# A change to a kernel

A Trainium2 kernel in Tile for eight cores. Each change is traced through the code before it is run; then its result is given, and at the end why.

## The inputs

From the reference program:

~~~python
D_MODEL = 2048
BATCH = 1
SEQ = 256
DEPTH = 1
PLE_DIM = 256
D_CONV = D_MODEL // 2
CONV_K = 3
D_REC = D_MODEL // 2
HG_HEAD_DIM = 128
HG_HEADS = D_REC // HG_HEAD_DIM
HG_VDIM = D_REC // HG_HEADS
CHUNK = 64
EPS = 1e-6
LB_FLOOR = 1e-30
IN_SPLITS = [D_CONV, D_CONV, D_CONV, D_CONV,
             D_REC, D_REC, D_REC, D_REC,
             D_MODEL, D_MODEL]
IN_COLS = sum(IN_SPLITS)
kernel_name = "hybrid_shortconv_hgrn2_gated_merge"
_drawn_inputs = setup_float32
def setup_float32(seed: int = 0) -> dict:
    key = jax.random.key(0)
    ks = jax.random.split(key, 16)
    f32 = jnp.float32
    nrm = lambda k, shp: jax.random.normal(k, shp, f32)
    return {
        "x": nrm(ks[0], (BATCH, SEQ, D_MODEL)),
        "p": nrm(ks[1], (DEPTH, BATCH, SEQ, PLE_DIM)),
        "norm_mix_g": 1.0 + 0.02 * nrm(ks[2], (DEPTH, D_MODEL)),
        "w_in": nrm(ks[3], (DEPTH, D_MODEL, IN_COLS)) * D_MODEL ** -0.5,
        "conv_w": nrm(ks[4], (DEPTH, CONV_K, D_CONV)) * CONV_K ** -0.5,
        "lb_param": 0.1 * nrm(ks[5], (DEPTH, D_REC)),
        "hg_norm_g": 1.0 + 0.02 * nrm(ks[6], (DEPTH, D_REC)),
        "w_a_out": nrm(ks[7], (DEPTH, D_CONV, D_MODEL)) * D_CONV ** -0.5,
        "w_b_out": nrm(ks[8], (DEPTH, D_REC, D_MODEL)) * D_REC ** -0.5,
        "w_o": nrm(ks[9], (DEPTH, D_MODEL, D_MODEL)) * D_MODEL ** -0.5,
        "ple_norm_g": 1.0 + 0.02 * nrm(ks[10], (DEPTH, D_MODEL)),
        "w_ple_gate": nrm(ks[11], (DEPTH, D_MODEL, D_MODEL)) * D_MODEL ** -0.5,
        "w_ple_proj": nrm(ks[12], (DEPTH, PLE_DIM, D_MODEL)) * PLE_DIM ** -0.5,
        "final_norm_g": 1.0 + 0.02 * nrm(ks[13], (D_MODEL,)),
    }
def setup_float32(seed=0):
    import zlib
    import numpy as np
    out = dict(_drawn_inputs(seed))
    spreads = {}
    factors = {'norm_mix_g': 4.066,
     'hg_norm_g': 64.0,
     'ple_norm_g': 64.0,
     'final_norm_g': 7.689,
     'p': 8.0,
     'w_ple_gate': 8.0,
     'w_ple_proj': 8.0}
    for name, (base, spread) in spreads.items():
        noise = np.random.default_rng([zlib.crc32(name.encode()), seed]).standard_normal(out[name].shape)
        drawn = base * np.exp(spread * noise) if base else spread * noise
        out[name] = __import__('jax').numpy.asarray(drawn.astype(out[name].dtype))
    for name, factor in factors.items():
        out[name] = (out[name] * factor).astype(out[name].dtype)
    return out
def setup_inputs():
    return {k: jnp.asarray(v).astype(jnp.bfloat16) for k, v in setup_float32(0).items()}
~~~

## The kernel

This version passes the check below.

~~~python
import ml_dtypes
import numpy as np
import concourse.bass as bass
from concourse import mybir
from concourse.kernels.custom_comms.operand import DstId, remote_transfer
from concourse.libnrt import PhysicalAddress, get_dma_mask_from_physical, logical_to_physical_core_id
FULL = ("core_a", "core_b", "hbm")
BF = mybir.dt.bfloat16
F32 = mybir.dt.float32
U8 = mybir.dt.uint8
ACTF = mybir.ActivationFunctionType
ALU = mybir.AluOpType
EPS = 1e-6
LEVELS = (0, 1, 2, 4, 8, 16, 32, 64)
def input_shard_spec():
    cols = (None, None, FULL)
    return {
        "w_a_out": cols,
        "w_b_out": cols,
        "w_o": cols,
        "w_ple_gate": cols,
        "w_ple_proj": cols,
        "conv_w": cols,
        "hg_norm_g": (None, FULL),
        "ple_norm_g": (None, FULL),
        "final_norm_g": (FULL,),
    }
def _constants():
    s = np.arange(128)[:, None]
    t = np.arange(128)[None, :]
    masks = []
    for b in LEVELS:
        if b == 0:
            mk = s == t
        else:
            mk = (s // (2 * b) == t // (2 * b)) & ((s // b) % 2 == 0) & ((t // b) % 2 == 1)
        masks.append(mk)
    return np.stack(masks, axis=1).astype(np.uint8)
def _engines(src, dst, taken, n):
    free = get_dma_mask_from_physical(src, dst) & ~taken
    mine = [e for e in range(16) if free >> e & 1][:n]
    assert len(mine) == n
    return sum(1 << e for e in mine)
def kernel(tc, ins, outs):
    nc = tc.nc
    out = outs[0]
    V, S, G, T, SP = nc.vector, nc.scalar, nc.gpsimd, nc.tensor, nc.sync
    masks_d = nc.inline_tensor(_constants().reshape(128, -1), name="hg_masks")
    ident_d = nc.inline_tensor(np.eye(128).astype(ml_dtypes.bfloat16), name="ident_bf")
    identf_d = nc.inline_tensor(np.eye(128).astype(np.float32), name="ident_f32")
    pid = SP.partition_id()
    with (
        tc.sbuf_pool(name="w", bufs=1) as wp,
        tc.sbuf_pool(name="act", bufs=1) as ap,
        tc.sbuf_pool(name="tmp", bufs=2) as tp,
        tc.psum_pool(name="ps", bufs=4) as pp,
    ):
        ya_all = ap.tile([128, 8, 256], BF, name="ya_all")
        yb_all = ap.tile([128, 8, 256], BF, name="yb_all")
        m_all = [ap.tile([128, 8, 2, 128], BF, name=f"m_all{h}") for h in range(2)]
        z_all = [ap.tile([128, 8, 2, 128], BF, name=f"z_all{h}") for h in range(2)]
        s_all = [ap.tile([128, 8, 1], F32, name=f"s_all{h}") for h in range(2)]
        o_all = [ap.tile([128, 8, 258], BF, name=f"o_all{h}") for h in range(2)]
        L = [ap.tile([128, 2, 256], F32, name=f"L{i}") for i in range(4)]
        shared = [*L, ya_all, yb_all, *m_all, *z_all, *s_all, *o_all]
        x0 = ins["x"][0]
        xtm = ap.tile([128, 2, 2048], BF, name="xtm")
        xv = x0.rearrange("(h p) d -> p h d", p=128)
        ident = wp.tile([128, 128], BF, name="ident")
        identf = wp.tile([128, 128], F32, name="identf")
        masks = wp.tile([128, len(LEVELS), 128], U8, name="masks")
        rows = ap.tile([32, 128], BF, name="rows")
        V.memset(rows[:], 0.0)
        S.dma_start(out=ident[:], in_=ident_d[:, :])
        S.dma_start(out=rows[0:16, :], in_=ins["norm_mix_g"][0].rearrange("(a p) -> a p", p=128))
        S.dma_start(out=rows[16:19, :], in_=ins["conv_w"][0])
        S.dma_start(out=rows[19:20, :], in_=ins["hg_norm_g"][:, :])
        S.dma_start(out=rows[20:22, :], in_=ins["ple_norm_g"][0].rearrange("(a p) -> a p", p=128))
        wiv = ins["w_in"][0].rearrange("(a p) n -> p a n", p=128)
        def wtile():
            return wp.tile([128, 8, 256], BF, name="wt", tag="wt", bufs=4)
        def pair_cols(s0, s1):
            return pid * 128 + (pid % 2) * ((s1 - s0) * 1024 - 128) + s0 * 1024
        phases = [pair_cols(4, 5), pair_cols(6, 7), pair_cols(0, 2), pair_cols(1, 3), pid * 256 + 8192, pid * 256 + 10240]
        wt = []
        def load_phase(ph, parts=1):
            for a in range(2):
                t = wtile()
                n = 8 // parts
                for j in range(parts):
                    SP.dma_start(out=t[:, j * n:(j + 1) * n, :],
                                 in_=wiv[:, 8 * a + j * n:8 * a + (j + 1) * n, bass.ds(phases[ph], 256)])
                wt.append(t)
        t0, t1 = wtile(), wtile()
        wt += [t0, t1]
        for c in range(4):
            SP.dma_start(out=xtm[:, :, c * 512:(c + 1) * 512], in_=xv[:, :, c * 512:(c + 1) * 512])
            t = wt[c // 2]
            SP.dma_start(out=t[:, (c % 2) * 4:(c % 2) * 4 + 4, :],
                         in_=wiv[:, 4 * c:4 * c + 4, bass.ds(phases[0], 256)])
        S.dma_start(out=identf[:], in_=identf_d[:, :])
        load_phase(1)
        S.dma_start(out=masks[:].rearrange("p l t -> p (l t)"), in_=masks_d[:, :])
        for ph in range(2, 6):
            load_phase(ph)
        xown = ap.tile([128, 2, 256], BF, name="xown")
        SP.dma_start(out=xown[:], in_=xv[:, :, bass.ds(pid * 256, 256)])
        w_a, w_b = wtile(), wtile()
        SP.dma_start(out=w_a[:], in_=ins["w_a_out"][0].rearrange("(a p) n -> p a n", p=128))
        SP.dma_start(out=w_b[:], in_=ins["w_b_out"][0].rearrange("(a p) n -> p a n", p=128))
        pt = ap.tile([128, 2, 256], BF, name="pt")
        SP.dma_start(out=pt[:], in_=ins["p"][0, 0].rearrange("(h p) d -> p h d", p=128))
        w_pr = wp.tile([128, 2, 256], BF, name="w_pr")
        SP.dma_start(out=w_pr[:], in_=ins["w_ple_proj"][0].rearrange("(a p) n -> p a n", p=128))
        g3 = wp.tile([128, 256], BF, name="g3")
        SP.dma_start(out=g3[:], in_=ins["final_norm_g"][:].partition_broadcast(128))
        w_o = wp.tile([128, 16, 256], BF, name="w_o")
        w_g = wp.tile([128, 16, 256], BF, name="w_g")
        def load_late(dst, src):
            v = ins[src][0].rearrange("(a p) n -> p a n", p=128)
            G.memset(dst[0:1, 0:16:8, 0:1], 0.0)
            for a in range(2):
                SP.dma_start(out=dst[:, a * 8:a * 8 + 8, :], in_=v[:, a * 8:a * 8 + 8, :])
        mhalf = wp.tile([128, 2], F32, name="mhalf")
        V.memset(mhalf[:], -0.5)
        ones_b = wp.tile([128, 128], BF, name="ones_b")
        V.memset(ones_b[:], 1.0)
        AT = ap.tile([128, 3, 128], BF, name="AT")
        V.memset(AT[:], 0.0)
        cu = ap.tile([128, 258], F32, name="cu")
        V.memset(cu[:, 0:2], 0.0)
        qbs = [ap.tile([128, 256], BF, name=f"qb{i}") for i in range(2)]
        kbs = [ap.tile([128, 256], BF, name=f"kb{i}") for i in range(2)]
        for t in (*qbs, *kbs):
            V.memset(t[:], 0.0)
        def psum(shape, dt=F32, tag="ps", bufs=4):
            return pp.tile(shape, dt, name=tag, tag=tag, bufs=bufs)
        with tc.collective(
            replica_groups=[list(range(8))], shared_outs=[t[:] for t in shared], sems=14
        ) as cc:
            sems = list(cc.sems)
            def gather(dst, src, pattern):
                sem = sems.pop(0)
                inc = cc.remote_dma_broadcast_einops(dst, src, remote_sem=sem, repeat=pattern)
                cc.wait_inc(sem, inc, acquire=[dst])
            def swap(dst, src):
                sem = sems.pop(0)
                for arm in tc.SwitchCoreId([mybir.EngineType.Pool], n=128):
                    r = arm.logical % 8
                    taken, ts = 0, []
                    for d in range(2):
                        ph = logical_to_physical_core_id(arm.logical - r % 2 + d, 0, trn_type="TRN2")
                        pa = PhysicalAddress.from_phys(ph)
                        mask = _engines(arm.pa.phys, ph, taken, 8)
                        taken |= mask
                        ts.append(remote_transfer(dst_ids=[DstId(rid=pa.rid, pnc=pa.pnc)], dma_engine_mask=mask,
                                                  remote_sem=sem.sem, src=src[:, d, :], dst=dst[:, r % 2, :]))
                    cc.remote_dma_fused(ts)
                cc.wait_inc(sem, 16, acquire=[dst])
            def rsqrt_mean(r, total, n):
                w = r.shape[1]
                V.tensor_scalar(r[:], total, 1.0 / n, EPS, ALU.mult, ALU.add)
                G.tensor_tensor(r[:], r[:], mhalf[:, 0:w], ALU.pow)
            def token_bcast(r, dst):
                for h in range(2):
                    T.matmul(dst[:, h * 128:(h + 1) * 128], r[:, h:h + 1].to_broadcast([128, 128]), identf[:],
                             start=True, stop=True)
            gp = psum([128, 32], BF, tag="tr", bufs=2)
            T.transpose(gp[:, 0:32], rows[:], ident[0:32, 0:32])
            gcol = wp.tile([128, 22], F32, name="gcol")
            V.tensor_copy(gcol[:], gp[:, 0:22])
            gbf = wp.tile([128, 16], BF, name="gbf")
            V.tensor_copy(gbf[:], gp[:, 0:16])
            xT = ap.tile([128, 16, 256], BF, name="xT")
            sqp = ap.tile([128, 2, 4], F32, name="sqp")
            def proj_part(ps, w, k0, k1, off):
                for k in range(k0, k1):
                    for d in range(2):
                        T.matmul(ps[d][:], w[:, k - off, d * 128:(d + 1) * 128], xT[:, k, :],
                                 start=(k == 0), stop=(k == 15))
            def x_chunk(c):
                for h in range(2):
                    junk = tp.tile([128, 512], BF, name="junk")
                    S.activation(junk[:], xtm[:, h, c * 512:(c + 1) * 512], ACTF.Square,
                                 accum_out=sqp[:, h, c:c + 1])
                tps = psum([128, 4, 256], BF, tag="tr", bufs=2)
                for kk in range(4):
                    for h in range(2):
                        T.transpose(tps[:, kk, h * 128:(h + 1) * 128],
                                    xtm[:, h, (4 * c + kk) * 128:(4 * c + kk + 1) * 128], ident[:])
                V.tensor_tensor(xT[:, 4 * c:4 * c + 4, :], tps[:],
                                gbf[:, 4 * c:4 * c + 4].unsqueeze(2).to_broadcast([128, 4, 256]), ALU.mult)
            ps = [psum([128, 256]) for _ in range(2)]
            x_chunk(0)
            for c in range(4):
                if c < 3:
                    x_chunk(c + 1)
                proj_part(ps, wt[c // 2], 4 * c, 4 * c + 4, (c // 2) * 8)
            r1 = ap.tile([128, 2], F32, name="r1")
            V.tensor_reduce(r1[:], sqp[:], mybir.AxisListType.X, ALU.add)
            rsqrt_mean(r1, r1[:], 2048)
            rps = psum([128, 256], F32, tag="tr", bufs=2)
            token_bcast(r1, rps)
            rbc = ap.tile([128, 256], F32, name="rbc")
            V.tensor_copy(rbc[:], rps[:])
            def f32t(name):
                return ap.tile([128, 256], F32, name=name)
            def scaled(ps, dst):
                V.tensor_tensor(dst, ps[:], rbc[:], ALU.mult)
            def pair_out(ps, i):
                u = tp.tile([128, 2, 256], F32, name="u")
                for d in range(2):
                    scaled(ps[d], u[:, d, :])
                swap(L[i][:], u)
            pair_out(ps, 0)
            Q, K, f, sq = f32t("Q"), f32t("K"), f32t("f"), f32t("sq")
            def level_mm(b):
                i = LEVELS.index(b) if b < 128 else len(LEVELS)
                qb, kb = qbs[i % 2], kbs[i % 2]
                if b == 0:
                    S.copy(qb[:], Q[:])
                    S.copy(kb[:], K[:])
                else:
                    def half(t, w):
                        return t[:].rearrange("p (n two b) -> p n two b", two=2, b=b)[:, :, w, :]
                    S.copy(half(qb, 1), half(Q, 1))
                    S.copy(half(kb, 0), half(K, 0))
                lp = psum([128, 2, 128], F32, tag="lv", bufs=2)
                yield
                if b < 128:
                    for tl in range(2):
                        sl = slice(tl * 128, tl * 128 + 128)
                        T.matmul(lp[:, tl, :], kb[:, sl], qb[:, sl], start=True, stop=True)
                    mk = masks[:, i, :].unsqueeze(1).to_broadcast([128, 2, 128])
                    V.copy_predicated(AT[:, 0:3:2, :], mk, lp[:])
                else:
                    T.matmul(lp[:, 0, :], kb[:, 0:128], qb[:, 128:256], start=True, stop=True)
                    V.tensor_copy(AT[:, 1, :], lp[:, 0, :])
            def hgrn():
                S.activation(f[:], L[0][:, 1, :], ACTF.Sigmoid)
                S.activation(sq[:], L[0][:, 0, :], ACTF.Sigmoid)
                S.activation(K[:], L[0][:, 1, :], ACTF.Sigmoid, scale=-1.0)
                V.tensor_tensor(Q[:], L[0][:, 0, :], sq[:], ALU.mult)
                V.tensor_scalar(f[:], f[:], 1e-30, None, ALU.add)
                pend = level_mm(0)
                next(pend)
                V.tensor_tensor(Q[:], Q[:], f[:], ALU.mult)
                Tb = f
                b = 1
                while True:
                    nxt = level_mm(b)
                    next(nxt)
                    if b < 128:
                        n = 128 // b
                        q4 = Q[:].rearrange("p (n two b) -> p n two b", two=2, b=b)
                        k4 = K[:].rearrange("p (n two b) -> p n two b", two=2, b=b)
                        tv = Tb[:].rearrange("p (n two) -> p n two", two=2)
                        V.tensor_tensor(q4[:, :, 1, :], q4[:, :, 1, :],
                                        tv[:, :, 0].unsqueeze(2).to_broadcast([128, n, b]), ALU.mult)
                        V.tensor_tensor(k4[:, :, 0, :], k4[:, :, 0, :],
                                        tv[:, :, 1].unsqueeze(2).to_broadcast([128, n, b]), ALU.mult)
                        if b < 64:
                            T2 = ap.tile([128, n], F32, name=f"T{2 * b}")
                            V.tensor_tensor(T2[:], tv[:, :, 0], tv[:, :, 1], ALU.mult)
                            Tb = T2
                    yield
                    for _ in pend:
                        pass
                    pend = nxt
                    if b == 128:
                        break
                    b *= 2
                yield
                for _ in pend:
                    pass
            hg = hgrn()
            def step(n=1):
                for _ in range(n):
                    next(hg, None)
            def phase(ph, steps):
                ps = [psum([128, 256]) for _ in range(2)]
                for c in range(4):
                    proj_part(ps, wt[2 * ph + c // 2], 4 * c, 4 * c + 4, (c // 2) * 8)
                    step(steps[c])
                return ps
            pair_out(phase(1, (0, 0, 0, 1)), 1)
            ps = phase(2, (1, 1, 1, 1))
            og = L[1][:, 1, :]
            vT = ap.tile([128, 256], BF, name="vT")
            S.copy(vT[:], L[1][:, 0, :])
            sog = f32t("sog")
            S.activation(sog[:], og, ACTF.Sigmoid)
            pair_out(ps, 2)
            vps = psum([128, 2, 128], BF, tag="tr", bufs=2)
            for h in range(2):
                T.transpose(vps[:, h, :], vT[:, h * 128:(h + 1) * 128], ident[:])
            vv = ap.tile([128, 2, 128], BF, name="vv")
            V.tensor_copy(vv[:], vps[:])
            V.scalar_tensor_tensor(sog[:], sog[:], gcol[:, 19:20], og, ALU.mult, ALU.mult)
            pair_out(phase(3, (1, 1, 1, 1)), 3)
            V.tensor_tensor(cu[:, 2:258], L[2][:, 0, :], L[2][:, 1, :], ALU.mult)
            cv = f32t("cv")
            V.tensor_scalar(cv[:], cu[:, 2:258], gcol[:, 18:19], None, ALU.mult)
            V.scalar_tensor_tensor(cv[:], cu[:, 1:257], gcol[:, 17:18], cv[:], ALU.mult, ALU.add)
            V.scalar_tensor_tensor(cv[:], cu[:, 0:256], gcol[:, 16:17], cv[:], ALU.mult, ALU.add)
            sg = ap.tile([128, 2, 2, 256], F32, name="sg")
            sza = f32t("sza")
            ya = ap.tile([128, 256], BF, name="ya")
            ps = phase(4, (1, 1, 1, 1))
            V.tensor_tensor(cv[:], cv[:], L[3][:, 0, :], ALU.mult)
            S.activation(sza[:], L[3][:, 1, :], ACTF.Sigmoid)
            V.tensor_tensor(sza[:], sza[:], L[3][:, 1, :], ALU.mult)
            V.tensor_tensor(ya[:], cv[:], sza[:], ALU.mult)
            gather(ya_all[:], ya[:], "R p t -> S p R t")
            load_late(w_o, "w_o")
            for c in range(2):
                scaled(ps[c], sg[:, 0, c, :])
            step(20)
            ops = psum([128, 256], F32, tag="lv", bufs=2)
            T.matmul(ops[:], vv[:, 0, :], AT[:, 0:2, :].rearrange("p a t -> p (a t)"), start=True, stop=False)
            T.matmul(ops[:, 128:256], vv[:, 1, :], AT[:, 2, :], start=False, stop=True)
            osq = ap.tile([128, 256], BF, name="osq")
            S.activation(osq[:], ops[:], ACTF.Square)
            ps = [psum([128, 256]) for _ in range(2)]
            proj_part(ps, wt[10], 0, 4, 0)
            sps = psum([128, 2], F32, tag="tr", bufs=2)
            for h in range(2):
                T.matmul(sps[:, h:h + 1], osq[:, h * 128:(h + 1) * 128], ones_b[:, 0:1], start=True, stop=True)
            ro = ap.tile([128, 2], F32, name="ro")
            rsqrt_mean(ro, sps[:], 128)
            proj_part(ps, wt[10], 4, 8, 0)
            proj_part(ps, wt[11], 8, 10, 8)
            bps = psum([128, 256], F32, tag="tr", bufs=2)
            token_bcast(ro, bps)
            rst = f32t("rst")
            V.tensor_tensor(rst[:], bps[:], sog[:], ALU.mult)
            yb = ap.tile([128, 256], BF, name="yb")
            V.tensor_tensor(yb[:], ops[:], rst[:], ALU.mult)
            gather(yb_all[:], yb[:], "R p t -> S p R t")
            load_late(w_g, "w_ple_gate")
            proj_part(ps, wt[11], 10, 16, 8)
            for c in range(2):
                S.activation(sg[:, 0, c, :], sg[:, 0, c, :], ACTF.Sigmoid)
            for c in range(2):
                scaled(ps[c], sg[:, 1, c, :])
                S.activation(sg[:, 1, c, :], sg[:, 1, c, :], ACTF.Sigmoid)
            xTo = ap.tile([128, 2, 256], F32, name="xTo")
            xps = psum([128, 2, 256], BF, tag="tr", bufs=2)
            pps = psum([128, 2, 256], BF, tag="tr", bufs=2)
            for c in range(2):
                for h in range(2):
                    T.transpose(xps[:, c, h * 128:(h + 1) * 128], xown[:, h, c * 128:(c + 1) * 128], ident[:])
                    T.transpose(pps[:, c, h * 128:(h + 1) * 128], pt[:, h, c * 128:(c + 1) * 128], ident[:])
            V.tensor_copy(xTo[:], xps[:])
            xTg = ap.tile([128, 2, 256], F32, name="xTg")
            for c in range(2):
                V.tensor_scalar(xTg[:, c, :], xTo[:, c, :], gcol[:, 20 + c:21 + c], None, ALU.mult)
            pT = ap.tile([128, 2, 256], BF, name="pT")
            V.tensor_copy(pT[:], pps[:])
            pj = ap.tile([128, 2, 256], F32, name="pj")
            for h in range(2):
                ps = psum([128, 256])
                for c in range(2):
                    T.matmul(ps[:], pT[:, c, h * 128:(h + 1) * 128], w_pr[:, c, :], start=(c == 0), stop=(c == 1))
                S.copy(pj[:, h, :], ps[:])
            for h in range(2):
                ts = slice(h * 128, h * 128 + 128)
                pa = psum([128, 2, 128])
                for c in range(2):
                    for k in range(8):
                        T.matmul(pa[:, c, :], w_a[:, k, c * 128:(c + 1) * 128], ya_all[:, k, ts],
                                 start=(k == 0), stop=(k == 7))
                pb = psum([128, 2, 128])
                for c in range(2):
                    for k in range(8):
                        T.matmul(pb[:, c, :], w_b[:, k, c * 128:(c + 1) * 128], yb_all[:, k, ts],
                                 start=(k == 0), stop=(k == 7))
                ma = tp.tile([128, 2, 128], F32, name="ma")
                V.tensor_tensor(ma[:], pa[:], sg[:, 0, :, ts], ALU.mult)
                mb = tp.tile([128, 2, 128], F32, name="mb")
                V.tensor_tensor(mb[:], pb[:], sg[:, 1, :, ts], ALU.mult)
                m = tp.tile([128, 2, 128], BF, name="m")
                V.tensor_tensor(m[:], ma[:], mb[:], ALU.add)
                gather(m_all[h][:], m[:], "R p c t -> S p R c t")
            x2t = ap.tile([128, 2, 256], F32, name="x2t")
            for h in range(2):
                ts = slice(h * 128, h * 128 + 128)
                ps = psum([128, 2, 128])
                for c in range(2):
                    for k in range(16):
                        T.matmul(ps[:, c, :], w_o[:, k, c * 128:(c + 1) * 128], m_all[h][:, k // 2, k % 2, :],
                                 start=(k == 0), stop=(k == 15))
                z = tp.tile([128, 2, 128], BF, name="z")
                for c in range(2):
                    V.scalar_tensor_tensor(z[:, c, :], ps[:, c, :], gcol[:, 20 + c:21 + c], xTg[:, c, ts],
                                           ALU.mult, ALU.add)
                gather(z_all[h][:], z[:], "R p c t -> S p R c t")
                x2 = tp.tile([128, 2, 128], F32, name="x2")
                V.tensor_tensor(x2[:], ps[:], xTo[:, :, ts], ALU.add)
                xt = psum([128, 2, 128], F32, tag="tr", bufs=2)
                for c in range(2):
                    T.transpose(xt[:, c, :], x2[:, c, :], identf[:])
                V.tensor_copy(x2t[:, h, :], xt[:].rearrange("p c t -> p (c t)"))
                s2 = tp.tile([128, 1], F32, name="s2")
                j2 = tp.tile([128, 256], BF, name="j2")
                S.activation(j2[:], xt[:].rearrange("p c t -> p (c t)"), ACTF.Square, accum_out=s2[:])
                gather(s_all[h][:], s2[:], "R p o -> S p R o")
            for h in range(2):
                r2 = tp.tile([128, 1], F32, name="r2")
                V.tensor_reduce(r2[:], s_all[h][:].rearrange("p r o -> p o r"), mybir.AxisListType.X, ALU.add)
                rsqrt_mean(r2, r2[:], 2048)
                ps = psum([128, 256])
                for k in range(16):
                    T.matmul(ps[:], z_all[h][:, k // 2, k % 2, :], w_g[:, k, :], start=(k == 0), stop=(k == 15))
                gt = tp.tile([128, 256], F32, name="gt")
                S.activation(gt[:], ps[:], ACTF.Sigmoid, scale=r2[:])
                V.tensor_tensor(gt[:], gt[:], pj[:, h, :], ALU.mult)
                x3 = tp.tile([128, 256], F32, name="x3")
                V.tensor_tensor(x3[:], gt[:], x2t[:, h, :], ALU.add)
                z3 = tp.tile([128, 258], BF, name="z3")
                V.tensor_tensor(z3[:, 0:256], x3[:], g3[:], ALU.mult)
                j3 = tp.tile([128, 256], BF, name="j2")
                s3 = tp.tile([128, 1], F32, name="s2")
                S.activation(j3[:], x3[:], ACTF.Square, accum_out=s3[:])
                V.tensor_copy(z3[:, 256:257], s3[:])
                V.tensor_tensor(z3[:, 257:258], s3[:], z3[:, 256:257], ALU.subtract)
                gather(o_all[h][:], z3[:], "R p d -> S p R d")
            for h in range(2):
                r3 = tp.tile([128, 1], F32, name="r3")
                V.tensor_reduce(r3[:], o_all[h][:, :, 256:258], mybir.AxisListType.XY, ALU.add)
                rsqrt_mean(r3, r3[:], 2048)
                of = tp.tile([128, 8, 256], BF, name="of")
                V.tensor_scalar(of[:], o_all[h][:, :, 0:256], r3[:], None, ALU.mult)
                SP.dma_start(out=out[0, h * 128:(h + 1) * 128, :], in_=of[:].rearrange("p r d -> p (r d)"))
~~~

## The check

Each version is built for the chip and then run in the instruction-level simulator with its race detector on. The run must end, and the outputs must be finite and agree with the reference within bounds. A version can fail by a data race, a semaphore race, a deadlock, NaN or inf, wrong values, a read of memory that it has not written, or a refusal by the build. The simulator fills memory that was never written with NaN and refuses most reads of bytes that still belong to an earlier tile. Tile gives a tile its slot at its first write; tiles of one tag take their slots in the order in which the code first writes them, while other ready work may be reordered; a deadlock over slots is found when the kernel is built. The race detector takes semaphore waits and drains, with what follows from them, as order. Queue order serves between TensorE's matmuls and transposes, except in the row-tile case below; on another engine it does not order a compute instruction's write after an earlier compute instruction's read, whatever the distance. It also counts as data races, when nothing orders them, two engines on one PSUM bank and 32-partition quadrant, reads included; two matmuls from different row tiles of one tiling mode into one bank and quadrant; and two Pool instructions in which different Q7 cores both read or both write the same 16 partitions, the cores being counted from each operand's start partition. A wait on an engine's compute instruction covers its earlier compute instructions. Most reads of SBUF or PSUM bytes last written under another tensor's name are refused, padding included.

## Change 1, to the kernel above

~~~diff
--- before.py
+++ after.py
@@ -57,25 +57,31 @@
     ):
         ya_all = ap.tile([128, 8, 256], BF, name="ya_all")
         yb_all = ap.tile([128, 8, 256], BF, name="yb_all")
-        m_all = [ap.tile([128, 8, 2, 128], BF, name=f"m_all{h}") for h in range(2)]
+        m_all = [ap.tile([128, 8, 2, 64], BF, name=f"m_all{h}") for h in range(4)]
         z_all = [ap.tile([128, 8, 2, 128], BF, name=f"z_all{h}") for h in range(2)]
         s_all = [ap.tile([128, 8, 1], F32, name=f"s_all{h}") for h in range(2)]
-        o_all = [ap.tile([128, 8, 258], BF, name=f"o_all{h}") for h in range(2)]
+        o_all = [ap.tile([128, 8, 256], BF, name=f"o_all{h}") for h in range(2)]
+        t_all = [ap.tile([128, 8, 1], F32, name=f"t_all{h}") for h in range(2)]
         L = [ap.tile([128, 2, 256], F32, name=f"L{i}") for i in range(4)]
-        shared = [*L, ya_all, yb_all, *m_all, *z_all, *s_all, *o_all]
+        shared = [*L, ya_all, yb_all, *m_all, *z_all, *s_all, *o_all, *t_all]
         x0 = ins["x"][0]
         xtm = ap.tile([128, 2, 2048], BF, name="xtm")
         xv = x0.rearrange("(h p) d -> p h d", p=128)
         ident = wp.tile([128, 128], BF, name="ident")
         identf = wp.tile([128, 128], F32, name="identf")
         masks = wp.tile([128, len(LEVELS), 128], U8, name="masks")
+        grow = ap.tile([16, 128], BF, name="grow")
+        S.dma_start(out=grow[:], in_=ins["norm_mix_g"][0].rearrange("(a p) -> a p", p=128))
+        S.dma_start(out=ident[:], in_=ident_d[:, :])
+        for h in range(2):
+            G.memset(o_all[h][:], 0.0)
+            G.memset(t_all[h][:], 0.0)
+        warm = ap.tile([128, 256], BF, name="warm")
+        V.memset(warm[:], 0.0)
+        wact = ap.tile([128, 1], F32, name="wact")
+        S.activation(wact[:], warm[:, 0:1], ACTF.Sigmoid)
         rows = ap.tile([32, 128], BF, name="rows")
         V.memset(rows[:], 0.0)
-        S.dma_start(out=ident[:], in_=ident_d[:, :])
-        S.dma_start(out=rows[0:16, :], in_=ins["norm_mix_g"][0].rearrange("(a p) -> a p", p=128))
-        S.dma_start(out=rows[16:19, :], in_=ins["conv_w"][0])
-        S.dma_start(out=rows[19:20, :], in_=ins["hg_norm_g"][:, :])
-        S.dma_start(out=rows[20:22, :], in_=ins["ple_norm_g"][0].rearrange("(a p) -> a p", p=128))
         wiv = ins["w_in"][0].rearrange("(a p) n -> p a n", p=128)
         def wtile():
             return wp.tile([128, 8, 256], BF, name="wt", tag="wt", bufs=4)
@@ -98,28 +104,26 @@
             t = wt[c // 2]
             SP.dma_start(out=t[:, (c % 2) * 4:(c % 2) * 4 + 4, :],
                          in_=wiv[:, 4 * c:4 * c + 4, bass.ds(phases[0], 256)])
-        S.dma_start(out=identf[:], in_=identf_d[:, :])
+        SP.dma_start(out=identf[:], in_=identf_d[:, :])
         load_phase(1)
-        S.dma_start(out=masks[:].rearrange("p l t -> p (l t)"), in_=masks_d[:, :])
-        for ph in range(2, 6):
-            load_phase(ph)
+        SP.dma_start(out=rows[0:3, :], in_=ins["conv_w"][0])
+        SP.dma_start(out=rows[3:4, :], in_=ins["hg_norm_g"][:, :])
+        SP.dma_start(out=rows[4:6, :], in_=ins["ple_norm_g"][0].rearrange("(a p) -> a p", p=128))
+        SP.dma_start(out=masks[:].rearrange("p l t -> p (l t)"), in_=masks_d[:, :])
+        pt = ap.tile([128, 2, 256], BF, name="pt")
+        w_pr = wp.tile([128, 2, 256], BF, name="w_pr")
+        g3 = wp.tile([128, 256], BF, name="g3")
         xown = ap.tile([128, 2, 256], BF, name="xown")
-        SP.dma_start(out=xown[:], in_=xv[:, :, bass.ds(pid * 256, 256)])
-        w_a, w_b = wtile(), wtile()
-        SP.dma_start(out=w_a[:], in_=ins["w_a_out"][0].rearrange("(a p) n -> p a n", p=128))
-        SP.dma_start(out=w_b[:], in_=ins["w_b_out"][0].rearrange("(a p) n -> p a n", p=128))
-        pt = ap.tile([128, 2, 256], BF, name="pt")
-        SP.dma_start(out=pt[:], in_=ins["p"][0, 0].rearrange("(h p) d -> p h d", p=128))
-        w_pr = wp.tile([128, 2, 256], BF, name="w_pr")
-        SP.dma_start(out=w_pr[:], in_=ins["w_ple_proj"][0].rearrange("(a p) n -> p a n", p=128))
-        g3 = wp.tile([128, 256], BF, name="g3")
-        SP.dma_start(out=g3[:], in_=ins["final_norm_g"][:].partition_broadcast(128))
+        w_a = wp.tile([128, 8, 256], BF, name="w_a")
+        w_b = wp.tile([128, 8, 256], BF, name="w_b")
         w_o = wp.tile([128, 16, 256], BF, name="w_o")
         w_g = wp.tile([128, 16, 256], BF, name="w_g")
-        def load_late(dst, src):
+        def after(dst, src):
+            V.tensor_copy(dst, src)
+        def load_late(dst, src, gate, nk):
             v = ins[src][0].rearrange("(a p) n -> p a n", p=128)
-            G.memset(dst[0:1, 0:16:8, 0:1], 0.0)
-            for a in range(2):
+            for a in range(nk):
+                after(dst[0:1, a * 8, 0:1], gate)
                 SP.dma_start(out=dst[:, a * 8:a * 8 + 8, :], in_=v[:, a * 8:a * 8 + 8, :])
         mhalf = wp.tile([128, 2], F32, name="mhalf")
         V.memset(mhalf[:], -0.5)
@@ -136,7 +140,7 @@
         def psum(shape, dt=F32, tag="ps", bufs=4):
             return pp.tile(shape, dt, name=tag, tag=tag, bufs=bufs)
         with tc.collective(
-            replica_groups=[list(range(8))], shared_outs=[t[:] for t in shared], sems=14
+            replica_groups=[list(range(8))], shared_outs=[t[:] for t in shared], sems=20
         ) as cc:
             sems = list(cc.sems)
             def gather(dst, src, pattern):
@@ -165,10 +169,26 @@
                 for h in range(2):
                     T.matmul(dst[:, h * 128:(h + 1) * 128], r[:, h:h + 1].to_broadcast([128, 128]), identf[:],
                              start=True, stop=True)
-            gp = psum([128, 32], BF, tag="tr", bufs=2)
-            T.transpose(gp[:, 0:32], rows[:], ident[0:32, 0:32])
-            gcol = wp.tile([128, 22], F32, name="gcol")
-            V.tensor_copy(gcol[:], gp[:, 0:22])
+            def to_root(h, z, st):
+                sem = sems.pop(0)
+                for arm in tc.SwitchCoreId([mybir.EngineType.Pool], n=128):
+                    r = arm.logical % 8
+                    ph = logical_to_physical_core_id(arm.logical - r, 0, trn_type="TRN2")
+                    pa = PhysicalAddress.from_phys(ph)
+                    m0 = _engines(arm.pa.phys, ph, 0, 7)
+                    m1 = _engines(arm.pa.phys, ph, m0, 1)
+                    dst = [DstId(rid=pa.rid, pnc=pa.pnc)]
+                    cc.remote_dma_fused([
+                        remote_transfer(dst_ids=dst, dma_engine_mask=m0, remote_sem=sem.sem, src=z[:], dst=o_all[h][:, r, :]),
+                        remote_transfer(dst_ids=dst, dma_engine_mask=m1, remote_sem=sem.sem, src=st[:], dst=t_all[h][:, r, :]),
+                    ])
+                    if r == 0:
+                        cc.wait_inc(sem, 64, acquire=[o_all[h][:], t_all[h][:]])
+            wps = psum([128, 256], F32, tag="lv", bufs=2)
+            for _ in range(11):
+                T.matmul(wps[:], warm[:, 0:128], warm[:], start=True, stop=True)
+            gp = psum([128, 16], BF, tag="tr", bufs=2)
+            T.transpose(gp[:, 0:16], grow[:], ident[0:16, 0:16])
             gbf = wp.tile([128, 16], BF, name="gbf")
             V.tensor_copy(gbf[:], gp[:, 0:16])
             xT = ap.tile([128, 16, 256], BF, name="xT")
@@ -212,7 +232,25 @@
                 for d in range(2):
                     scaled(ps[d], u[:, d, :])
                 swap(L[i][:], u)
-            pair_out(ps, 0)
+                return u
+            u0 = pair_out(ps, 0)
+            rp = psum([128, 32], BF, tag="tr", bufs=2)
+            T.transpose(rp[:, 0:32], rows[:], ident[0:32, 0:32])
+            gcol = wp.tile([128, 6], F32, name="gcol")
+            V.tensor_copy(gcol[:], rp[:, 0:6])
+            t4 = wtile()
+            after(t4[0:1, 0, 0:1], u0[0:1, 1, 0:1])
+            wt.append(t4)
+            SP.dma_start(out=t4[:], in_=wiv[:, 0:8, bass.ds(phases[2], 256)])
+            t5 = wtile()
+            wt.append(t5)
+            SP.dma_start(out=t5[:], in_=wiv[:, 8:16, bass.ds(phases[2], 256)])
+            for ph in range(3, 6):
+                load_phase(ph)
+            SP.dma_start(out=xown[:], in_=xv[:, :, bass.ds(pid * 256, 256)])
+            SP.dma_start(out=pt[:], in_=ins["p"][0, 0].rearrange("(h p) d -> p h d", p=128))
+            SP.dma_start(out=w_pr[:], in_=ins["w_ple_proj"][0].rearrange("(a p) n -> p a n", p=128))
+            SP.dma_start(out=g3[:], in_=ins["final_norm_g"][:].partition_broadcast(128))
             Q, K, f, sq = f32t("Q"), f32t("K"), f32t("f"), f32t("sq")
             def level_mm(b):
                 i = LEVELS.index(b) if b < 128 else len(LEVELS)
@@ -296,13 +334,13 @@
                 T.transpose(vps[:, h, :], vT[:, h * 128:(h + 1) * 128], ident[:])
             vv = ap.tile([128, 2, 128], BF, name="vv")
             V.tensor_copy(vv[:], vps[:])
-            V.scalar_tensor_tensor(sog[:], sog[:], gcol[:, 19:20], og, ALU.mult, ALU.mult)
+            V.scalar_tensor_tensor(sog[:], sog[:], gcol[:, 3:4], og, ALU.mult, ALU.mult)
             pair_out(phase(3, (1, 1, 1, 1)), 3)
             V.tensor_tensor(cu[:, 2:258], L[2][:, 0, :], L[2][:, 1, :], ALU.mult)
             cv = f32t("cv")
-            V.tensor_scalar(cv[:], cu[:, 2:258], gcol[:, 18:19], None, ALU.mult)
-            V.scalar_tensor_tensor(cv[:], cu[:, 1:257], gcol[:, 17:18], cv[:], ALU.mult, ALU.add)
-            V.scalar_tensor_tensor(cv[:], cu[:, 0:256], gcol[:, 16:17], cv[:], ALU.mult, ALU.add)
+            V.tensor_scalar(cv[:], cu[:, 2:258], gcol[:, 2:3], None, ALU.mult)
+            V.scalar_tensor_tensor(cv[:], cu[:, 1:257], gcol[:, 1:2], cv[:], ALU.mult, ALU.add)
+            V.scalar_tensor_tensor(cv[:], cu[:, 0:256], gcol[:, 0:1], cv[:], ALU.mult, ALU.add)
             sg = ap.tile([128, 2, 2, 256], F32, name="sg")
             sza = f32t("sza")
             ya = ap.tile([128, 256], BF, name="ya")
@@ -312,7 +350,8 @@
             V.tensor_tensor(sza[:], sza[:], L[3][:, 1, :], ALU.mult)
             V.tensor_tensor(ya[:], cv[:], sza[:], ALU.mult)
             gather(ya_all[:], ya[:], "R p t -> S p R t")
-            load_late(w_o, "w_o")
+            load_late(w_a, "w_a_out", ya[0:1, 0:1], 1)
+            load_late(w_b, "w_b_out", ya[0:1, 0:1], 1)
             for c in range(2):
                 scaled(ps[c], sg[:, 0, c, :])
             step(20)
@@ -337,7 +376,7 @@
             yb = ap.tile([128, 256], BF, name="yb")
             V.tensor_tensor(yb[:], ops[:], rst[:], ALU.mult)
             gather(yb_all[:], yb[:], "R p t -> S p R t")
-            load_late(w_g, "w_ple_gate")
+            load_late(w_o, "w_o", yb[0:1, 0:1], 2)
             proj_part(ps, wt[11], 10, 16, 8)
             for c in range(2):
                 S.activation(sg[:, 0, c, :], sg[:, 0, c, :], ACTF.Sigmoid)
@@ -345,90 +384,105 @@
                 scaled(ps[c], sg[:, 1, c, :])
                 S.activation(sg[:, 1, c, :], sg[:, 1, c, :], ACTF.Sigmoid)
             xTo = ap.tile([128, 2, 256], F32, name="xTo")
-            xps = psum([128, 2, 256], BF, tag="tr", bufs=2)
-            pps = psum([128, 2, 256], BF, tag="tr", bufs=2)
-            for c in range(2):
+            xTg = ap.tile([128, 2, 256], F32, name="xTg")
+            pT = ap.tile([128, 2, 256], BF, name="pT")
+            pj = ap.tile([128, 2, 256], F32, name="pj")
+            def own_columns():
+                xps = psum([128, 2, 256], BF, tag="tr", bufs=2)
+                pps = psum([128, 2, 256], BF, tag="tr", bufs=2)
+                for c in range(2):
+                    for h in range(2):
+                        T.transpose(xps[:, c, h * 128:(h + 1) * 128], xown[:, h, c * 128:(c + 1) * 128], ident[:])
+                        T.transpose(pps[:, c, h * 128:(h + 1) * 128], pt[:, h, c * 128:(c + 1) * 128], ident[:])
+                S.copy(xTo[:], xps[:])
+                S.copy(pT[:], pps[:])
+                for c in range(2):
+                    G.tensor_scalar(xTg[:, c, :], xTo[:, c, :], gcol[:, 4 + c:5 + c], None, ALU.mult)
+            def proj_p():
                 for h in range(2):
-                    T.transpose(xps[:, c, h * 128:(h + 1) * 128], xown[:, h, c * 128:(c + 1) * 128], ident[:])
-                    T.transpose(pps[:, c, h * 128:(h + 1) * 128], pt[:, h, c * 128:(c + 1) * 128], ident[:])
-            V.tensor_copy(xTo[:], xps[:])
-            xTg = ap.tile([128, 2, 256], F32, name="xTg")
-            for c in range(2):
-                V.tensor_scalar(xTg[:, c, :], xTo[:, c, :], gcol[:, 20 + c:21 + c], None, ALU.mult)
-            pT = ap.tile([128, 2, 256], BF, name="pT")
-            V.tensor_copy(pT[:], pps[:])
-            pj = ap.tile([128, 2, 256], F32, name="pj")
-            for h in range(2):
-                ps = psum([128, 256])
-                for c in range(2):
-                    T.matmul(ps[:], pT[:, c, h * 128:(h + 1) * 128], w_pr[:, c, :], start=(c == 0), stop=(c == 1))
-                S.copy(pj[:, h, :], ps[:])
-            for h in range(2):
-                ts = slice(h * 128, h * 128 + 128)
-                pa = psum([128, 2, 128])
+                    ps = psum([128, 256])
+                    for c in range(2):
+                        T.matmul(ps[:], pT[:, c, h * 128:(h + 1) * 128], w_pr[:, c, :], start=(c == 0), stop=(c == 1))
+                    S.copy(pj[:, h, :], ps[:])
+            own_columns()
+            for h in range(4):
+                ts = slice(h * 64, h * 64 + 64)
+                pa = psum([128, 2, 64])
                 for c in range(2):
                     for k in range(8):
                         T.matmul(pa[:, c, :], w_a[:, k, c * 128:(c + 1) * 128], ya_all[:, k, ts],
                                  start=(k == 0), stop=(k == 7))
-                pb = psum([128, 2, 128])
+                pb = psum([128, 2, 64])
                 for c in range(2):
                     for k in range(8):
                         T.matmul(pb[:, c, :], w_b[:, k, c * 128:(c + 1) * 128], yb_all[:, k, ts],
                                  start=(k == 0), stop=(k == 7))
-                ma = tp.tile([128, 2, 128], F32, name="ma")
+                ma = tp.tile([128, 2, 64], F32, name="ma")
                 V.tensor_tensor(ma[:], pa[:], sg[:, 0, :, ts], ALU.mult)
-                mb = tp.tile([128, 2, 128], F32, name="mb")
+                mb = tp.tile([128, 2, 64], F32, name="mb")
                 V.tensor_tensor(mb[:], pb[:], sg[:, 1, :, ts], ALU.mult)
-                m = tp.tile([128, 2, 128], BF, name="m")
+                m = tp.tile([128, 2, 64], BF, name="m", bufs=4)
                 V.tensor_tensor(m[:], ma[:], mb[:], ALU.add)
                 gather(m_all[h][:], m[:], "R p c t -> S p R c t")
+                if h == 0:
+                    load_late(w_g, "w_ple_gate", m[0:1, 0, 0:1], 2)
+            proj_p()
+            x2T = ap.tile([128, 2, 256], F32, name="x2T")
             x2t = ap.tile([128, 2, 256], F32, name="x2t")
+            r2s = []
+            for q in range(4):
+                h = q // 2
+                ts = slice(q * 64, q * 64 + 64)
+                ps = psum([128, 2, 64])
+                for c in range(2):
+                    for k in range(16):
+                        T.matmul(ps[:, c, :], w_o[:, k, c * 128:(c + 1) * 128], m_all[q][:, k // 2, k % 2, :],
+                                 start=(k == 0), stop=(k == 15))
+                z = tp.tile([128, 2, 64], BF, name="z", bufs=4)
+                for c in range(2):
+                    V.scalar_tensor_tensor(z[:, c, :], ps[:, c, :], gcol[:, 4 + c:5 + c], xTg[:, c, ts],
+                                           ALU.mult, ALU.add)
+                gather(z_all[h][:, :, :, (q % 2) * 64:(q % 2) * 64 + 64], z[:], "R p c t -> S p R c t")
+                V.tensor_tensor(x2T[:, :, ts], ps[:], xTo[:, :, ts], ALU.add)
+                if q % 2:
+                    xt = psum([128, 2, 128], F32, tag="tr", bufs=2)
+                    for c in range(2):
+                        T.transpose(xt[:, c, :], x2T[:, c, h * 128:(h + 1) * 128], identf[:])
+                    s2 = tp.tile([128, 1], F32, name="s2")
+                    j2 = tp.tile([128, 256], BF, name="j2")
+                    S.activation(j2[:], xt[:].rearrange("p c t -> p (c t)"), ACTF.Square, accum_out=s2[:])
+                    V.tensor_copy(x2t[:, h, :], xt[:].rearrange("p c t -> p (c t)"))
+                    gather(s_all[h][:], s2[:], "R p o -> S p R o")
+                    r2 = tp.tile([128, 1], F32, name="r2")
+                    V.tensor_reduce(r2[:], s_all[h][:].rearrange("p r o -> p o r"), mybir.AxisListType.X, ALU.add)
+                    rsqrt_mean(r2, r2[:], 2048)
+                    r2s.append(r2)
             for h in range(2):
-                ts = slice(h * 128, h * 128 + 128)
-                ps = psum([128, 2, 128])
-                for c in range(2):
+                x3 = tp.tile([128, 256], F32, name="x3")
+                z3 = tp.tile([128, 256], BF, name="z3")
+                gt = tp.tile([128, 256], F32, name="gt")
+                s3 = tp.tile([128, 2], F32, name="s3")
+                for n in range(2):
+                    cs = slice(n * 128, n * 128 + 128)
+                    ps = psum([128, 128])
                     for k in range(16):
-                        T.matmul(ps[:, c, :], w_o[:, k, c * 128:(c + 1) * 128], m_all[h][:, k // 2, k % 2, :],
+                        T.matmul(ps[:], z_all[h][:, k // 2, k % 2, :], w_g[:, k, cs],
                                  start=(k == 0), stop=(k == 15))
-                z = tp.tile([128, 2, 128], BF, name="z")
-                for c in range(2):
-                    V.scalar_tensor_tensor(z[:, c, :], ps[:, c, :], gcol[:, 20 + c:21 + c], xTg[:, c, ts],
-                                           ALU.mult, ALU.add)
-                gather(z_all[h][:], z[:], "R p c t -> S p R c t")
-                x2 = tp.tile([128, 2, 128], F32, name="x2")
-                V.tensor_tensor(x2[:], ps[:], xTo[:, :, ts], ALU.add)
-                xt = psum([128, 2, 128], F32, tag="tr", bufs=2)
-                for c in range(2):
-                    T.transpose(xt[:, c, :], x2[:, c, :], identf[:])
-                V.tensor_copy(x2t[:, h, :], xt[:].rearrange("p c t -> p (c t)"))
-                s2 = tp.tile([128, 1], F32, name="s2")
-                j2 = tp.tile([128, 256], BF, name="j2")
-                S.activation(j2[:], xt[:].rearrange("p c t -> p (c t)"), ACTF.Square, accum_out=s2[:])
-                gather(s_all[h][:], s2[:], "R p o -> S p R o")
-            for h in range(2):
-                r2 = tp.tile([128, 1], F32, name="r2")
-                V.tensor_reduce(r2[:], s_all[h][:].rearrange("p r o -> p o r"), mybir.AxisListType.X, ALU.add)
-                rsqrt_mean(r2, r2[:], 2048)
-                ps = psum([128, 256])
-                for k in range(16):
-                    T.matmul(ps[:], z_all[h][:, k // 2, k % 2, :], w_g[:, k, :], start=(k == 0), stop=(k == 15))
-                gt = tp.tile([128, 256], F32, name="gt")
-                S.activation(gt[:], ps[:], ACTF.Sigmoid, scale=r2[:])
-                V.tensor_tensor(gt[:], gt[:], pj[:, h, :], ALU.mult)
-                x3 = tp.tile([128, 256], F32, name="x3")
-                V.tensor_tensor(x3[:], gt[:], x2t[:, h, :], ALU.add)
-                z3 = tp.tile([128, 258], BF, name="z3")
-                V.tensor_tensor(z3[:, 0:256], x3[:], g3[:], ALU.mult)
-                j3 = tp.tile([128, 256], BF, name="j2")
-                s3 = tp.tile([128, 1], F32, name="s2")
-                S.activation(j3[:], x3[:], ACTF.Square, accum_out=s3[:])
-                V.tensor_copy(z3[:, 256:257], s3[:])
-                V.tensor_tensor(z3[:, 257:258], s3[:], z3[:, 256:257], ALU.subtract)
-                gather(o_all[h][:], z3[:], "R p d -> S p R d")
+                    S.activation(gt[:, cs], ps[:], ACTF.Sigmoid, scale=r2s[h][:])
+                    V.tensor_tensor(gt[:, cs], gt[:, cs], pj[:, h, cs], ALU.mult)
+                    V.tensor_tensor(x3[:, cs], gt[:, cs], x2t[:, h, cs], ALU.add)
+                    V.tensor_tensor(z3[:, cs], x3[:, cs], g3[:, cs], ALU.mult)
+                    j3 = tp.tile([128, 128], BF, name="j3")
+                    S.activation(j3[:], x3[:, cs], ACTF.Square, accum_out=s3[:, n:n + 1])
+                st = tp.tile([128, 1], F32, name="st")
+                V.tensor_tensor(st[:], s3[:, 0:1], s3[:, 1:2], ALU.add)
+                to_root(h, z3, st)
             for h in range(2):
                 r3 = tp.tile([128, 1], F32, name="r3")
-                V.tensor_reduce(r3[:], o_all[h][:, :, 256:258], mybir.AxisListType.XY, ALU.add)
+                V.tensor_reduce(r3[:], t_all[h][:].rearrange("p r o -> p o r"), mybir.AxisListType.X, ALU.add)
                 rsqrt_mean(r3, r3[:], 2048)
                 of = tp.tile([128, 8, 256], BF, name="of")
-                V.tensor_scalar(of[:], o_all[h][:, :, 0:256], r3[:], None, ALU.mult)
-                SP.dma_start(out=out[0, h * 128:(h + 1) * 128, :], in_=of[:].rearrange("p r d -> p (r d)"))
+                for n in range(2):
+                    V.tensor_scalar(of[:, 4 * n:4 * n + 4, :], o_all[h][:, 4 * n:4 * n + 4, :], r3[:], None, ALU.mult)
+                    (SP if n == 0 else S).dma_start(out=out[0, h * 128:(h + 1) * 128, n * 1024:(n + 1) * 1024],
+                                 in_=of[:, 4 * n:4 * n + 4, :].rearrange("p r d -> p (r d)"))
~~~

### Trace

1. Hunks in order.
(a) `m_all` becomes four `[128,8,2,64]` tiles; `o_all` narrows to 256; `t_all` is new and joins `shared`.
(b) `grow` is loaded, `o_all` and `t_all` are zeroed on Pool, `warm` and `wact` are added, and the `rows` loads move to SP at rows 0:6.
(c) Loads of phases 2 to 5 move; `w_a`, `w_b` get their own tiles; `load_late` gains a gate and a count.
(d) `sems=20`; `to_root`; eleven warm matmuls in tag `lv`; the transpose of `grow` in tag `tr`.
(e) `pair_out` returns `u`; `rp`, `gcol[128,6]`, `t4`, `t5` and the later loads follow.
(f) `gcol` indices shift.
(g) `w_a`/`w_b` are gated on `ya`, `w_o` on `yb`, `w_g` on `m`.
(h) `own_columns`, `proj_p`, four merge quarters, four `z` quarters, halved gate columns, `to_root`, and a split output.

2. Column indices. Rows 0:3 hold `conv_w[0]`, whose sharded row is 1024/8 = 128 wide; row 3 holds `hg_norm_g`, rows 4:6 `ple_norm_g` (256 = 2×128). `gcol` copies columns 0:6 of `rp`. Uses: 18→2, 17→1, 16→0, 19→3, 20+c→4+c. All map. `V.memset(rows[:], 0.0)` covers rows 6:32 before the transpose. `gbf` now comes from `grow`, 16 rows against `ident[0:16, 0:16]`, output `[128,16]`, an even count of 2-byte elements with unit step, so the paired writes land where named. `gp` gets a `tr` bank; the tile that reuses it waits for `V.tensor_copy(gbf[:], ...)`.

3. Slots of `wt`, bufs=4. `wt` 0,1 hold phase 0 and 2,3 phase 1. `t4` is first written by `after(t4[0:1, 0, 0:1], u0[0:1, 1, 0:1])` on Vector. It needs slot 0 free, hence the phase 0 matmuls on k 0..7; `u0` itself needs all of them. Nothing in that chain needs `t4`. `t5` takes the slot of `t1`, already read. `wt[6]` needs the slot of `wt[2]`, freed by phase 1 matmuls, which need only `wt[2]`, `wt[3]` and `xT`. `wt[8]` waits for phase 2, which needs `t4`, `t5`, queued earlier on SP. `wt[10]` waits for phase 3. Behind them on SP lie `xown`, `pt`, `w_pr`, `g3`, none needed before phase 5. `w_a`, `w_b` left the tag, so fewer waits. List positions: `t4` and `t5` are appended as 4 and 5, then 6..11, matching `wt[2 * ph + c // 2]`. No cycle.

4. Gates. Is each an operand of matching shape? `dst[0:1, a * 8, 0:1]` is [1,1]; `ya[0:1, 0:1]`, `yb[0:1, 0:1]` and `m[0:1, 0, 0:1]` are [1,1]. For `w_a`, a=0 only; for `w_o`, `w_g`, a=0,1 give indices 0 and 8 of 16. The DMA then overwrites the marked element, a tracked write after write. The loads cover 8 or 16 k blocks in full, so no weight stays unwritten.

5. PSUM. Tags `ps` 4, `lv` 2, `tr` 2 give 8 banks. `wps` is written by eleven zero matmuls, each start and stop, and never read; its bank frees before the levels. `own_columns` holds both `tr` banks until the two `S.copy` reads; the next `tr` tile is `xt`. In `pa [128,2,64]`, c=0 finishes k=7 before c=1 starts, so the second start clears bits of a finished sum; the Trainium skill's PSUM page says bits are cleared, not data. `xt` is read by Scalar and then Vector on one bank: these are tracked accesses to one tile, serialised per bank.

6. Engines. `G.tensor_scalar(xTg..., xTo..., gcol...)` has only SBUF operands, so Pool's lack of PSUM access is respected. `S.copy(xTo[:], xps[:])` reads bf16 PSUM and writes SBUF. Added Pool work starts at partition 0 on 128 partitions, so each Q7 core keeps its own 16.

7. Semaphore count: swaps 4, `ya` and `yb` 2, `m` 4, `z` 4, `s` 2, `to_root` 2, in total 18 of 20.

8. Quarters. q=0: ts 0:64, `m_all[0]`, h=0, destination columns 0:64. q=1: 64:128, h=0, columns 64:128. q=3: 192:256, h=1, columns 64:128. Could the gate matmul on `z_all[0]` start after one gather? It reads all 128 tokens, and both `wait_inc` calls acquire their own slice under separate semaphores, so it needs both. `x2T` is transposed only at odd q, when both token slices are written. `m` and `z` have bufs=4, one per quarter. `r2` has two slots, with two tiles kept in `r2s`. `s3[:, n:n + 1]` fills columns 0 and 1, and `st` adds them: the full 256-column square sum.

9. `to_root` count. In `swap`, each destination gets two transfers of 8 engines and the wait is 16, so one increment per engine. Here a core sends 7 + 1 = 8, and 8 cores reach root with 64; `wait_inc(sem, 64, ...)` matches. A lower value cannot release it. Does 7 engines divide 128 partitions? It does not, and how the remote call splits rows is not printed. Slots: `o_all[h][:, r, :]` is [128,256] as `z3`; `t_all[h][:, r, :]` is [128,1] as `st`. The masks are disjoint by `taken`; whether eight engines exist for every pair to root rests on `get_dma_mask_from_physical`, not printed.

10. Can the zeroing on root wipe an arriving block? The memsets are traced before `tc.collective` on tiles listed in `shared_outs`. A peer reaches `to_root` only after the `z` and `s` gathers, which carry root's own data, sent from root's Pool after the memsets on that queue. Local order into the wait is by tile tracking of the acquired tiles; readers on Vector follow the arm block.

11. Other cores. With r≠0 there is no wait and nothing arrives; `o_all` and `t_all` hold zeros, `r3` is (1e-6)^-0.5 = 1000, and the product is 0, finite. Those cores write a zero `out`. Whether the check reads them is not in the printed lines; the zero fill serves exactly those reads.

12. Output. n=0 writes columns 0:1024 from ranks 0..3, n=1 columns 1024:2048 from ranks 4..7. Rank r owns columns 256r, as `w_o` is sharded. `t_all` sums eight fp32 totals over 2048, the same mean as before with less rounding.

13. Space. `w_a` and `w_b` add 8 KiB per partition, `x2T` 2 KiB, the rest little; the large tiles sum to roughly 150 KiB against about 208.

14. Weighing. No fault follows from the printed lines. The riskiest new access is Vector's read of `o_all[h]` and `t_all[h]` on root, closed by `cc.wait_inc(sem, 64, acquire=[o_all[h][:], t_all[h][:]])` with 8×8 increments. Residual doubts are the zero outputs on seven cores, which would be wrong values, and the 7-engine split. The forecast is a pass.

Verdict before the run: it passes the check (chance of passing: 75 in 100).

### Result

The version passed the check.

## Why change 1 passed

A near version read memory that it had not written, or went out of bounds:

~~~text
concourse.bass_interp.WorkerFailure: Worker process crashed during simulation: 2 (exit code 1), 3 (exit code 1)
Worker 2 raised RuntimeError: Attempt to read data for sbuf tensor t_all0_120 (id: 18) accessed memory that's uninitialized
(The other workers' errors are in this exception's `raised`, and on stderr.)
~~~

From that version to this one:

~~~diff
--- before.py
+++ after.py
@@ -74,4 +74,7 @@
         S.dma_start(out=grow[:], in_=ins["norm_mix_g"][0].rearrange("(a p) -> a p", p=128))
         S.dma_start(out=ident[:], in_=ident_d[:, :])
+        for h in range(2):
+            G.memset(o_all[h][:], 0.0)
+            G.memset(t_all[h][:], 0.0)
         warm = ap.tile([128, 256], BF, name="warm")
         V.memset(warm[:], 0.0)
~~~

`to_root` sends `z` and `st` only to the core with `r == 0`, yet every core runs `V.tensor_reduce(r3[:], t_all[h][:]...)` and then reads `o_all[h]`. On the seven other cores no transfer ever fills those tiles. Their wait does not help: arms may announce different totals, and the join pads them up to 64, so the wait passes while the bytes stay unwritten. The line that keeps this right is `G.memset(t_all[h][:], 0.0)` with `G.memset(o_all[h][:], 0.0)`.

The near version lacks exactly these lines. Worker 2 stopped on `t_all0_120` as "uninitialized", and worker 3 crashed too; the reader is that `tensor_reduce`, the only local read of `t_all[0]` in the code. The near version leaves `o_all` unwritten too, but the message names only `t_all0_120`; a version with `o_all` alone unwritten was not run. The rule that a read of unwritten memory fails comes from the check and the message.

On the root the zero fill cannot wipe an arriving block. The Pool `pow` on `r1` follows the memsets on Pool, TensorE waits for it in `token_bcast(r1, rps)`, and a wait on an engine's compute instruction covers its earlier compute instructions. All root data that peers need before `to_root` descends from `rbc`. Each of 8 cores adds 7 + 1 = 8, so 64 is the full count.

On a chip. No chip run of this version is shown, and a pass in the simulator leaves that open.

The trace in hindsight. The forecast was right. Step 11 decided it: it names the cores where nothing arrives and the zero fill that serves their reads. Its words "With r≠0 there is no wait" are false: the reads come after the join and wait for 64, which the join pads on those arms. Step 10 closed the memset against arrivals by "sent from root's Pool after the memsets on that queue", which is issue order only; a wait that does order them is the one on the Pool `pow` of `r1`. Steps 9 and 11 left open the 7-engine split, the masks and the zero `out` of seven cores; the run settles these for the simulator and the check. The 18 of 20 semaphores recount correctly.

To carry over. When a gather to all cores becomes a send to one, list every read of the destination that the other cores still execute, and find the local write that fills those bytes there and its order before the first arrival.
